# A change to a kernel

A Trainium2 kernel in Tile for eight cores. Each change is traced through the code before it is run; then its result is given, and at the end why.

## The inputs

From the reference program:

~~~python
D_MODEL = 1024
BATCH = 1
SEQ = 1024
DEPTH = 1
HGRN_EXPAND = 128
HGRN_HEADS = D_MODEL // HGRN_EXPAND
HGRN_DK = HGRN_EXPAND
HGRN_DV = D_MODEL // HGRN_HEADS
HGRN_K_WIDTH = HGRN_HEADS * HGRN_DK
HGRN_V_WIDTH = HGRN_HEADS * HGRN_DV
CHUNK = 64
CONV_CH = D_MODEL
CONV_K = 31
D_FF = 2816
FFN_RESIDUAL = 0.5
N_MOD = 9
EPS = 1e-6
IN_SIZES = (HGRN_K_WIDTH, HGRN_K_WIDTH, HGRN_V_WIDTH, HGRN_V_WIDTH, 2 * CONV_CH, D_MODEL, D_MODEL)
IN_WIDTH = sum(IN_SIZES)
IN_SPLITS = tuple(int(s) for s in np.cumsum(IN_SIZES)[:-1])
kernel_name = "hybrid_hgrn2_conformer_macaron_adaln"
_drawn_inputs = setup_float32
def setup_float32(seed: int = 0) -> dict:
    key = jax.random.key(0)
    ks = jax.random.split(key, 24)
    D, L = D_MODEL, DEPTH
    nrm = lambda k, shape, fan_in: jax.random.normal(k, shape, jnp.float32) * (fan_in ** -0.5)
    gain = lambda k, shape: 1.0 + 0.02 * jax.random.normal(k, shape, jnp.float32)
    small = lambda k, shape: 0.02 * jax.random.normal(k, shape, jnp.float32)
    return {
        "x": jax.random.normal(ks[0], (BATCH, SEQ, D), jnp.float32),
        "c": jax.random.normal(ks[1], (BATCH, D), jnp.float32),
        "ada_w": nrm(ks[2], (L, D, N_MOD * D), D),
        "ada_b": small(ks[3], (L, N_MOD * D)),
        "norm_ffn1": gain(ks[4], (L, D)),
        "ffn1_w_in": nrm(ks[5], (L, D, 2 * D_FF), D),
        "ffn1_w_out": nrm(ks[6], (L, D_FF, D), D_FF),
        "norm_mix": gain(ks[7], (L, D)),
        "mix_w_in": nrm(ks[8], (L, D, IN_WIDTH), D),
        "hgrn_lb": 0.1 * jax.random.normal(ks[9], (L + 1, HGRN_K_WIDTH), jnp.float32),
        "hgrn_g": gain(ks[10], (L, HGRN_V_WIDTH)),
        "hgrn_w_o": nrm(ks[11], (L, HGRN_V_WIDTH, D), HGRN_V_WIDTH),
        "conv_w": nrm(ks[12], (L, CONV_K, CONV_CH), CONV_K),
        "conv_b": small(ks[13], (L, CONV_CH)),
        "conv_ln_g": gain(ks[14], (L, CONV_CH)),
        "conv_ln_b": small(ks[15], (L, CONV_CH)),
        "conv_w_o": nrm(ks[16], (L, CONV_CH, D), CONV_CH),
        "mix_w_out": nrm(ks[17], (L, D, D), D),
        "norm_ffn2": gain(ks[18], (L, D)),
        "ffn2_w_in": nrm(ks[19], (L, D, 2 * D_FF), D),
        "ffn2_w_out": nrm(ks[20], (L, D_FF, D), D_FF),
        "norm_final": gain(ks[21], (D,)),
    }
def setup_float32(seed=0):
    import zlib
    import numpy as np
    out = dict(_drawn_inputs(seed))
    spreads = {}
    factors = {'norm_ffn1': 6.824,
     'norm_mix': 7.402,
     'hgrn_lb': 8.0,
     'hgrn_g': 24.258,
     'conv_b': 64.0,
     'conv_ln_g': 64.0,
     'conv_ln_b': 64.0,
     'norm_ffn2': 25.134,
     'norm_final': 7.779}
    for name, (base, spread) in spreads.items():
        noise = np.random.default_rng([zlib.crc32(name.encode()), seed]).standard_normal(out[name].shape)
        drawn = base * np.exp(spread * noise) if base else spread * noise
        out[name] = __import__('jax').numpy.asarray(drawn.astype(out[name].dtype))
    for name, factor in factors.items():
        out[name] = (out[name] * factor).astype(out[name].dtype)
    return out
def setup_inputs():
    return {k: jnp.asarray(v).astype(jnp.bfloat16) for k, v in setup_float32(0).items()}
~~~

## The kernel

This version passes the check below. Lines that stand in the diff are not repeated here, as marked.

~~~python
from concourse import mybir
from concourse.masks import make_identity
from concourse.replica_groups import get_cc_xor_peer_info
ACT = mybir.ActivationFunctionType
ALU = mybir.AluOpType
BF = mybir.dt.bfloat16
F32 = mybir.dt.float32
GROUPS = [list(range(8))]
P = 128
EPS = 1e-6
LB_FLOOR = 4.5e-5
CORES = ("core_a", "core_b", "hbm")
RING = 18
def input_shard_spec():
    return {
        "x": (None, ("core_a", "core_b"), None),
        "ffn1_w_out": (None, "hbm", None),
        "hgrn_lb": (None, CORES),
        "hgrn_g": (None, CORES),
        "conv_w": (None, None, CORES),
        "conv_b": (None, CORES),
    }
def kernel(tc, ins, outs):
    nc = tc.nc
    sync, act, dve, pool, pe = nc.sync, nc.scalar, nc.vector, nc.gpsimd, nc.tensor
    pid = sync.partition_id()
# ... lines 27 to 34 stand in the diff
        return i
    with (
        tc.sbuf_pool(name="const", bufs=1) as cp,
        tc.sbuf_pool(name="ring", bufs=RING) as rp,
        tc.sbuf_pool(name="work", bufs=1) as wp,
        tc.psum_pool(name="psum", bufs=1) as pp,
    ):
        def mm(name="mm"):
            return pp.tile([P, 512], F32, name=name, tag="mm", bufs=6)
        def tp(name="tp"):
            return pp.tile([P, 8, P], BF, name=name, tag="tp", bufs=2)
        def slot(shape, name):
            t = rp.tile([P, 2048], BF, name=name, tag="w")
            v = t[:]
            if len(shape) == 2:
# ... lines 50 to 73 stand in the diff
        pool.memset(ones128[:], 1.0 / 128)
        cmask = cp.tile([P, P], BF, name="cmask")
        pool.memset(cmask[:], 1.0)
        pool.affine_select(out=cmask[:], in_=cmask[:], compare_op=ALU.is_ge, fill=0.0, base=0,
                           pattern=[[1, P]], channel_multiplier=-1)
# ... lines 79 to 201 stand in the diff
        for c in range(11):
            for h in range(2):
                pe.matmul(po[h][:], lhsT=gT[:, c, 128:256], rhs=wo1[c][:, h * 512 : h * 512 + 512], start=(c == 0), stop=(c == 10))
        act.activation(part[:, 0:512], po[0][:], ACT.Copy)
        dve.tensor_copy(part[:, 512:1024], po[1][:])
        with tc.collective(replica_groups=GROUPS, shared_outs=[recv[:]], sems=1, stream="pair") as cc:
            for arm in tc.SwitchCoreId([mybir.EngineType.Pool], n=128):
                peer = get_cc_xor_peer_info(arm.logical, 1, node_id_4=arm.node_id_4)
                cc.remote_dma(recv[:], part[:], remote_sem=cc.sems[0], pid=peer.peer_pid,
# ... lines 211 to 262 stand in the diff
        dve.tensor_scalar(out=lbs[:, 4:5], in0=lbs[:, 1:2], scalar1=0.5, scalar2=0.5, op0=ALU.mult, op1=ALU.add)
        dve.tensor_scalar(out=lbs[:, 4:5], in0=lbs[:, 4:5], scalar1=LB_FLOOR, scalar2=None, op0=ALU.max)
        dve.tensor_add(lbs[:, 5:6], lbs[:, 4:5], lbs[:, 2:3])
# ... lines 266 to 276 stand in the diff
        for h in range(2):
            dve.scalar_tensor_tensor(out=upad[:, 32 + h * 512 : 32 + (h + 1) * 512], in0=H(tub, h), scalar=1.0, in1=proj("ua", h)[:], op0=ALU.add, op1=ALU.mult)
        vt = wp.tile([P, 8, P], BF, name="vt", tag="b2", bufs=15)
        for h in range(2):
            ps = mm("v")
# ... lines 282 to 301 stand in the diff
            d = wp.tile([P, 1024], F32, name=nm, tag="f4", bufs=8)
            dv = d[:].rearrange("p (n l) -> p n l", l=L)
            ref = bv[:, :, at : at + 1].to_broadcast([P, n, L])
            a0, a1_ = (ref, bv) if reverse else (bv, ref)
            dve.tensor_tensor(out=dv, in0=a0, in1=a1_, op=ALU.subtract)
            return d, dv
        eb = W("eb")
        act.activation(eb[:], b[:], ACT.Exp)
        dec = cp.tile([P, 8], F32, name="dec")
        act.activation(dec[:], b[:].rearrange("p (c l) -> p c l", l=P)[:, :, 127], ACT.Exp)
        qh = W("qh")
        dve.tensor_tensor(out=qh[:], in0=qs[:], in1=eb[:], op=ALU.mult)
        ds_, _ = rel(P, 127, "dS", reverse=True)
        ek = wp.tile([P, 1024], BF, name="ek", tag="b2", bufs=15)
        act.activation(ek[:], ds_[:], ACT.Exp)
        kh = W("kh")
        dve.tensor_tensor(out=kh[:], in0=kk[:], in1=ek[:], op=ALU.mult)
        dd, _ = rel(16, 7, "dD")
        eq = wp.tile([P, 1024], BF, name="eq", tag="b2", bufs=15)
        act.activation(eq[:], dd[:], ACT.Exp)
        q0 = W("q0")
        dve.tensor_tensor(out=q0[:], in0=qs[:], in1=eq[:], op=ALU.mult)
        ek0 = wp.tile([P, 1024], BF, name="ek0", tag="b2", bufs=15)
        act.activation(ek0[:], dd[:], ACT.Exp, scale=-1.0)
        k0 = W("k0")
        dve.tensor_tensor(out=k0[:], in0=kk[:], in1=ek0[:], op=ALU.mult)
        att = [mm("att"), mm("att")]
        A = lambda c: att[c // 4][:, (c % 4) * P : (c % 4 + 1) * P]
        for c in range(8):
            pe.matmul(A(c), lhsT=k0[:, c * P : (c + 1) * P], rhs=q0[:, c * P : (c + 1) * P], start=True, stop=True, skip_group_check=True)
        for L in (128, 64, 32):
            Hh = L // 2
            d, dv = rel(L, Hh - 1, f"d{L}")
            e = wp.tile([P, 1024], BF, name=f"e{L}", tag="b2", bufs=15)
            ev = e[:].rearrange("p (n l) -> p n l", l=L)
            act.activation(ev[:, :, Hh:], dv[:, :, Hh:], ACT.Exp)
            act.activation(ev[:, :, :Hh], dv[:, :, :Hh], ACT.Exp, scale=-1.0)
            x = wp.tile([P, 1024], BF, name=f"x{L}", tag="b2", bufs=15)
            xv = x[:].rearrange("p (n l) -> p n l", l=L)
            qv = qs[:].rearrange("p (n l) -> p n l", l=L)
            kv = kk[:].rearrange("p (n l) -> p n l", l=L)
            dve.tensor_tensor(out=xv[:, :, Hh:], in0=qv[:, :, Hh:], in1=ev[:, :, Hh:], op=ALU.mult)
            dve.tensor_tensor(out=xv[:, :, :Hh], in0=kv[:, :, :Hh], in1=ev[:, :, :Hh], op=ALU.mult)
            for c in range(8):
                for m in range(P // L):
                    s0 = m * L
                    base = c * P + s0
                    pe.matmul(A(c)[s0 : s0 + Hh, s0 + Hh : s0 + L], lhsT=x[:, base : base + Hh], rhs=x[:, base + Hh : base + L],
                              start=True, stop=True, skip_group_check=True)
        cm = cmask[:].bitcast(mybir.dt.uint16).unsqueeze(1).to_broadcast([P, 4, P])
        for h in range(2):
            dve.copy_predicated(attS[:, 4 * h : 4 * h + 4, :], cm, att[h][:].rearrange("p (c t) -> p c t", c=4))
        khp = tp("khp")
        for c in range(8):
            pe.transpose(khp[:, c, :], kh[:, c * P : (c + 1) * P], ident[:])
        khT = wp.tile([P, 8, P], BF, name="khT", tag="b2", bufs=15)
        act.activation(khT[:], khp[:], ACT.Copy)
        U = [mm("U"), mm("U")]
        for c in range(7):
            pe.matmul(U[c // 4][:, (c % 4) * P : (c % 4 + 1) * P], lhsT=khT[:, c, :], rhs=vt[:, c, :], start=True, stop=True)
        S = wp.tile([P, 8, P], F32, name="S", tag="f4", bufs=8)
        Sb = wp.tile([P, 8, P], BF, name="Sb", tag="b2", bufs=15)
        for c in range(1, 8):
            u = U[(c - 1) // 4][:, ((c - 1) % 4) * P : ((c - 1) % 4 + 1) * P]
            if c == 1:
                dve.tensor_copy(S[:, 1, :], u)
            else:
                dve.scalar_tensor_tensor(out=S[:, c, :], in0=S[:, c - 1, :], scalar=dec[:, c - 1 : c], in1=u, op0=ALU.mult, op1=ALU.add)
            if c in (3, 7):
                lo = 1 if c == 3 else 4
                pool.tensor_copy(Sb[:, lo : c + 1, :], S[:, lo : c + 1, :])
        oA = W("oA")
        for h in range(2):
            o = mm("o")
            for c in range(4 * h, 4 * h + 4):
                oc = o[:, (c % 4) * P : (c % 4 + 1) * P]
                pe.matmul(oc, lhsT=vt[:, c, :], rhs=attS[:, c, :], start=True, stop=(c == 0))
                if c:
                    pe.matmul(oc, lhsT=Sb[:, c, :], rhs=qh[:, c * P : (c + 1) * P], start=False, stop=True)
            sq = wp.tile([P, 512], BF, name="sq", tag="sq", bufs=2)
            act.activation(sq[:], o[:], ACT.Square)
            ms = mm("ms")
            pe.matmul(ms[:], lhsT=ones128[:], rhs=sq[:], start=True, stop=True)
            rt = wp.tile([P, 512], F32, name="rt", tag="b2", bufs=15)
            act.activation(rt[:], ms[:], ACT.Ln, bias=epst[:])
            act.activation(rt[:], rt[:], ACT.Exp, scale=-0.5)
            dve.tensor_tensor(out=rt[:], in0=rt[:], in1=o[:], op=ALU.mult)
            dve.tensor_tensor(out=H(oA, h), in0=rt[:], in1=H(og, h), op=ALU.mult)
        oall = wp.tile([P, 8, P], BF, name="oall")
# ... lines 391 to 408 stand in the diff
        for c in range(8):
            for h in range(2):
                pe.matmul(ya[h][:], lhsT=oall[:, c, :], rhs=who[c][:, h * 512 : h * 512 + 512], start=(c == 0), stop=(c == 7))
        mg = W("mg", F32, "ta")
        for h in range(2):
            dve.scalar_tensor_tensor(out=H(mg, h), in0=H(tg, h), scalar=1.0, in1=ya[h][:], op0=ALU.add, op1=ALU.mult)
        mu = mm("mu")
        for c in range(8):
            pe.matmul(mu[:, 0:P], lhsT=ones[:], rhs=yall[:, c, :], start=(c == 0), stop=(c == 7))
        yz = wp.tile([P, 8, P], F32, name="yz", tag="f4", bufs=8)
        dve.tensor_tensor(out=yz[:], in0=yall[:], in1=mu[:, 0:P].unsqueeze(1).to_broadcast([P, 8, P]), op=ALU.subtract)
        ysq = wp.tile([P, 8, P], BF, name="ysq", tag="b2", bufs=15)
        act.activation(ysq[:], yz[:], ACT.Square)
        va = mm("va")
        for c in range(8):
            pe.matmul(va[:, 0:P], lhsT=ones[:], rhs=ysq[:, c, :], start=(c == 0), stop=(c == 7))
        lr = cp.tile([P, P], F32, name="lr")
        act.activation(lr[:], va[:, 0:P], ACT.Ln, bias=epst[:])
        act.activation(lr[:], lr[:], ACT.Exp, scale=-0.5)
        dve.tensor_tensor(out=yz[:], in0=yz[:], in1=lr[:].unsqueeze(1).to_broadcast([P, 8, P]), op=ALU.mult)
        ys = wp.tile([P, 8, P], BF, name="ys", tag="b2", bufs=15)
        for c in range(8):
            act.activation(ys[:, c, :], yz[:, c, :], ACT.Silu, bias=lnb[:, c : c + 1], scale=lng[:, c : c + 1])
        yb = [mm("yb"), mm("yb")]
        for c in range(8):
            for h in range(2):
                pe.matmul(yb[h][:], lhsT=ys[:, c, :], rhs=wco[c][:, h * 512 : h * 512 + 512], start=(c == 0), stop=(c == 7))
        mb = W("mb", F32, "tb")
        mgb = W("mgb")
        for h in range(2):
            dve.scalar_tensor_tensor(out=H(mb, h), in0=tg[:, 1024 + h * 512 : 1536 + h * 512], scalar=1.0, in1=yb[h][:], op0=ALU.add, op1=ALU.mult)
            dve.tensor_tensor(out=H(mgb, h), in0=H(mb, h), in1=H(mg, h), op=ALU.add)
        mt = tp("mt")
        for k in range(8):
            pe.transpose(mt[:, k, :], mgb[:, k * P : (k + 1) * P], ident[:])
        mT = wp.tile([P, 8, P], BF, name="mT", tag="b2", bufs=15)
# ... lines 445 to 458 stand in the diff
        for g in range(6):
            fw = 512 if g < 5 else 256
            pss = []
            for s in range(2):
                sl = []
                kper = 2048 // fw
                for k0_ in range(0, 8, kper):
                    v = slot((kper, fw), f"w2_{g}_{s}_{k0_}")
                    lo = s * 2816 + g * 512
                    wdma(v, w2[0, k0_ * P : (k0_ + kper) * P, lo : lo + fw].rearrange("(k p) c -> p k c", p=P))
                    sl.append(v)
                ps = mm("f2")
                for k in range(8):
                    pe.matmul(ps[:, 0:fw], lhsT=h3[:, k, :], rhs=sl[k // kper][:, k % kper, :], start=(k == 0), stop=(k == 7))
                pss.append(ps)
            sa = wp.tile([P, 512], F32, name="sa2", tag="b2", bufs=15)
            act.activation(sa[:, 0:fw], pss[0][:, 0:fw], ACT.Silu)
            gg = wp.tile([P, 512], BF, name="gg2", tag="gg2", bufs=2)
            dve.tensor_tensor(out=gg[:, 0:fw], in0=sa[:, 0:fw], in1=pss[1][:, 0:fw], op=ALU.mult)
            t = tp("g2t")
            nf = fw // P
            for f in range(nf):
                pe.transpose(t[:, f, :], gg[:, f * P : (f + 1) * P], ident[:])
# ... lines 482 to 502 stand in the diff
~~~

## The check

Each version is built for the chip and then run in the instruction-level simulator with its race detector on. The run must end, and the outputs must be finite and agree with the reference within bounds. A version can fail by a data race, a semaphore race, a deadlock, NaN or inf, wrong values, a read of memory that it has not written, or a refusal by the build. The simulator fills memory that was never written with NaN and refuses most reads of bytes that still belong to an earlier tile. Tile gives a tile its slot at its first write; tiles of one tag take their slots in the order in which the code first writes them, while other ready work may be reordered; a deadlock over slots is found when the kernel is built.

## Change 1, to the kernel above

~~~diff
--- before.py
+++ after.py
@@ -27,8 +27,12 @@
     par = sync.snap(pid % 2)
     sync_dep = mybir.DependencyInfo(mybir.DependencyClass.Sync, mybir.DependencyReason.DATA)
     stream = []
-    def wdma(out, src):
+    def after(i, dep):
+        tc.add_manual_dep(i.ins, dep.ins.name, sync_dep, reason="keep the queue free for an exchange")
+    def wdma(out, src, gate=None):
         i = sync.dma_start(out=out, in_=src)
+        if gate is not None:
+            after(i, gate)
         stream.append(i)
         if len(stream) > 3:
             tc.add_manual_dep(i.ins, stream[-4].ins.name, sync_dep, reason="bounded weight queue")
@@ -50,24 +54,140 @@
                 return v.rearrange("p (a b) -> p a b", a=shape[0])
             return v.rearrange("p (a b c) -> p a b c", a=shape[0], b=shape[1])
         adaw = ins["ada_w"]
+        crow = cp.tile([16, P], BF, name="crow")
+        act.dma_start(out=crow[0:8, :], in_=ins["c"][0].rearrange("(k p) -> k p", p=P))
+        act.dma_start(out=crow[8:16, :], in_=ins["norm_ffn1"][0].rearrange("(k p) -> k p", p=P))
+        arow = cp.tile([72, P], BF, name="arow")
+        act.dma_start(out=arow[:], in_=ins["ada_b"][0].rearrange("(k p) -> k p", p=P))
         a1 = wp.tile([P, 8, 256], BF, name="a1", tag="f4", bufs=8)
         sync.dma_start(out=a1[:], in_=adaw[0, :, _ds(pid * 256, 256)].rearrange("(k p) c -> p k c", p=P))
-        prow = cp.tile([83, P], BF, name="prow")
-        act.dma_start(out=prow[0:8, :], in_=ins["c"][0].rearrange("(k p) -> k p", p=P))
         xt = cp.tile([P, 2, 1024], BF, name="xt")
         sync.dma_start(out=xt[:, 0, :], in_=ins["x"][0, _ds(par * P, P), :])
         sync.dma_start(out=xt[:, 1, :], in_=ins["x"][0, _ds(P - par * P, P), :])
-        for n, key in enumerate(("norm_ffn1", "norm_mix", "norm_ffn2", "conv_ln_g", "conv_ln_b")):
-            act.dma_start(out=prow[8 + 8 * n : 16 + 8 * n, :], in_=ins[key][0].rearrange("(k p) -> k p", p=P))
-        act.dma_start(out=prow[48:49, :], in_=ins["hgrn_g"][:, :])
-        act.dma_start(out=prow[49:50, :], in_=ins["conv_b"][:, :])
-        act.dma_start(out=prow[50:52, :], in_=ins["hgrn_lb"][:, :])
-        act.dma_start(out=prow[52:83, :], in_=ins["conv_w"][0])
-        arow = cp.tile([72, P], BF, name="arow")
-        act.dma_start(out=arow[:], in_=ins["ada_b"][0].rearrange("(k p) -> k p", p=P))
-        gfin = cp.tile([P, 1024], BF, name="gfin")
+        epst = cp.tile([P, 1], F32, name="epst")
+        dve.memset(epst[:], EPS)
+        warm = cp.tile([P, 1], F32, name="warm")
+        act.activation(warm[:], epst[:], ACT.Silu)
         ident = cp.tile([P, P], BF, name="ident")
         make_identity(nc, ident[:])
+        mhalf = cp.tile([P, 2], F32, name="mhalf")
+        pool.memset(mhalf[:], -0.5)
+        cs32 = cp.tile([P, 8], F32, name="cs32")
+        cs = cp.tile([P, 8, 2], BF, name="cs")
+        cps = tp("cps")
+        pe.transpose(cps[:, 0, 0:16], crow[:], ident[0:16, 0:16])
+        act.activation(cs32[:], cps[:, 0, 0:8], ACT.Silu)
+        dve.tensor_copy(cs[:, :, 0], cs32[:])
+        dve.tensor_sub(cs[:, :, 1], cs32[:], cs[:, :, 0])
+        nf1_ = cp.tile([P, 8], F32, name="nf1")
+        dve.tensor_copy(nf1_[:], cps[:, 0, 8:16])
+        nf1 = nf1_[:]
+        adab = cp.tile([P, 72], F32, name="adab")
+        aps = tp("aps")
+        pe.transpose(aps[:, 0, 0:72], arow[:], ident[0:72, 0:72])
+        dve.tensor_copy(adab[:], aps[:, 0, 0:72])
+        modT = cp.tile([P, 72], F32, name="modT")
+        modb = cp.tile([P, 72], BF, name="modb")
+        modl = cp.tile([P, 72], BF, name="modl")
+        def modulation(wt, n, base, nm):
+            ps = mm("modps")
+            for i in range(n):
+                for k in range(8):
+                    pe.matmul(ps[:, 2 * i : 2 * i + 2], lhsT=wt[:, k, i * P : (i + 1) * P], rhs=cs[:, k, :],
+                              start=(k == 0), stop=(k == 7))
+            mine = cp.tile([P, n], F32, name=nm + "mine")
+            last = dve.tensor_reduce(out=mine[:], in_=ps[:, 0 : 2 * n].rearrange("p (n t) -> p n t", t=2), op=ALU.add, axis=mybir.AxisListType.X)
+            every = cp.tile([P, 8, n], F32, name=nm + "every")
+            with tc.collective(replica_groups=GROUPS, shared_outs=[every[:]], sems=1) as cc:
+                inc = cc.remote_dma_broadcast_einops(every[:], mine[:], remote_sem=cc.sems[0], repeat="R p f -> S p R f")
+                cc.wait_inc(cc.sems[0], inc, acquire=[every[:]])
+            w = 8 * n
+            dve.tensor_add(modT[:, base : base + w], every[:].rearrange("p r f -> p (r f)"), adab[:, base : base + w])
+            return last
+        m1_sent = modulation(a1, 2, 0, "m1")
+        def scale_of(j, g, nm):
+            a = cp.tile([P, 8], F32, name=nm)
+            dve.scalar_tensor_tensor(out=a[:], in0=modT[:, 8 * j : 8 * j + 8], scalar=1.0, in1=g, op0=ALU.add, op1=ALU.mult)
+            return a
+        def square_sum(xin, acc):
+            junk = wp.tile([P, 1024], BF, name="junk", tag="b2", bufs=15)
+            act.activation(junk[:, 0 : xin.shape[-1]], xin, ACT.Square, scale=1.0 / 32, accum_out=acc)
+        def rms_halves(halves, nm):
+            ss = cp.tile([P, 2], F32, name=nm + "ss")
+            for i, hv in enumerate(halves):
+                square_sum(hv, ss[:, i : i + 1])
+            rs = cp.tile([P, 1], F32, name=nm + "rs")
+            pool.tensor_scalar(out=rs[:], in0=ss[:, 0:1], scalar1=ss[:, 1:2], scalar2=EPS, op0=ALU.add, op1=ALU.add)
+            pool.tensor_tensor(out=rs[:], in0=rs[:], in1=mhalf[:, 0:1], op=ALU.pow)
+            return rs[:]
+        def to_hT(xin, rs, a, j_sh, out, nm):
+            xn = wp.tile([P, 1024], BF, name="xn", tag="b2", bufs=15)
+            for h in range(2):
+                dve.tensor_scalar(out=xn[:, h * 512 : h * 512 + 512], in0=xin[:, h * 512 : h * 512 + 512], scalar1=rs, scalar2=None, op0=ALU.mult)
+            t = tp("hT" + nm)
+            for k in range(8):
+                pe.transpose(t[:, k, :], xn[:, k * P : (k + 1) * P], ident[:])
+            for k in range(8):
+                sh = modT[:, 8 * j_sh + k : 8 * j_sh + k + 1]
+                if k % 2:
+                    act.activation(out(k), t[:, k, :], ACT.Identity, bias=sh, scale=a[:, k : k + 1])
+                else:
+                    dve.tensor_scalar(out=out(k), in0=t[:, k, :], scalar1=a[:, k : k + 1], scalar2=sh, op0=ALU.mult, op1=ALU.add)
+        ssx = cp.tile([P, 2], F32, name="ssx")
+        for i in range(2):
+            square_sum(xt[:, i, :], ssx[:, i : i + 1])
+        pool.tensor_scalar(out=ssx[:], in0=ssx[:], scalar1=EPS, scalar2=None, op0=ALU.add)
+        rsx = cp.tile([P, 2], F32, name="rsx")
+        pool.tensor_tensor(out=rsx[:], in0=ssx[:], in1=mhalf[:], op=ALU.pow)
+        rs_x = [rsx[:, i : i + 1] for i in range(2)]
+        A1 = scale_of(1, nf1, "A1")
+        h1 = wp.tile([P, 8, 256], BF, name="h1", tag="f4", bufs=8)
+        for i in range(2):
+            to_hT(xt[:, i, :], rs_x[i], A1, 0, lambda k, i=i: h1[:, k, i * P : (i + 1) * P], f"1{i}")
+        prow = cp.tile([67, P], BF, name="prow")
+        prm = cp.tile([P, 67], F32, name="prm")
+        gfin = cp.tile([P, 1024], BF, name="gfin")
+        def late_params():
+            for n, key in enumerate(("norm_mix", "norm_ffn2", "conv_ln_g", "conv_ln_b")):
+                sync.dma_start(out=prow[8 * n : 8 + 8 * n, :], in_=ins[key][0].rearrange("(k p) -> k p", p=P))
+            sync.dma_start(out=prow[32:33, :], in_=ins["hgrn_g"][:, :])
+            sync.dma_start(out=prow[33:34, :], in_=ins["conv_b"][:, :])
+            sync.dma_start(out=prow[34:36, :], in_=ins["hgrn_lb"][:, :])
+            sync.dma_start(out=prow[36:67, :], in_=ins["conv_w"][0])
+        w1 = ins["ffn1_w_in"]
+        gT = wp.tile([P, 11, 256], BF, name="gT", tag="gT")
+        a2 = wp.tile([P, 8, 896], BF, name="a2", tag="big")
+        for g in range(6):
+            fw = 256 if g < 5 else 128
+            sl = []
+            for s in range(2):
+                t = rp.tile([P, 2048], BF, name=f"w1_{g}_{s}", tag="w")
+                v = t[:, 0 : 8 * fw].rearrange("p (k c) -> p k c", k=8)
+                wdma(v, w1[0, :, _ds(par * 1408 + (s * 2816 + g * 256), fw)].rearrange("(k p) c -> p k c", p=P),
+                     gate=m1_sent if (g, s) == (0, 1) else None)
+                sl.append(v)
+            if g == 0:
+                late_params()
+            if g == 3:
+                wdma(a2[:], adaw[0, :, _ds(pid * 896 + 2048, 896)].rearrange("(k p) c -> p k c", p=P))
+            for f in range(fw // P):
+                ps = mm("f1")
+                for s in range(2):
+                    for k in range(8):
+                        pe.matmul(ps[:, s * 256 : s * 256 + 256], lhsT=sl[s][:, k, f * P : (f + 1) * P], rhs=h1[:, k, :],
+                                  start=(k == 0), stop=(k == 7))
+                sa = wp.tile([P, 256], F32, name="sa", tag="sa", bufs=3)
+                act.activation(sa[:], ps[:, 0:256], ACT.Silu)
+                dve.tensor_tensor(out=gT[:, 2 * g + f, :], in0=sa[:], in1=ps[:, 256:512], op=ALU.mult)
+            if g == 3:
+                modulation(a2, 7, 16, "m2")
+                dve.tensor_copy(modb[:], modT[:])
+                dve.tensor_sub(modl[:], modT[:], modb[:])
+        pps = tp("pps")
+        pe.transpose(pps[:, 0, 0:67], prow[:], ident[0:67, 0:67])
+        dve.tensor_copy(prm[:], pps[:, 0, 0:67])
+        nmix, nf2, lng, lnb = (prm[:, 8 * n : 8 + 8 * n] for n in range(4))
+        hg, cb = prm[:, 32:33], prm[:, 33:34]
         ones = cp.tile([P, P], BF, name="ones")
         pool.memset(ones[:], 1.0 / 1024)
         ones128 = cp.tile([P, P], BF, name="ones128")
@@ -79,123 +199,54 @@
         smask = cp.tile([P, 8, P], F32, name="smask")
         pool.memset(smask[:], 1.0)
         pool.memset(smask[:, :, 0:1], 0.0)
-        epst = cp.tile([P, 1], F32, name="epst")
-        pool.memset(epst[:], EPS)
-        mhalf = cp.tile([P, 1], F32, name="mhalf")
-        pool.memset(mhalf[:], -0.5)
         attS = cp.tile([P, 8, P], BF, name="attS")
         pool.memset(attS[:], 0.0)
         upad = cp.tile([P, 32 + 1024], BF, name="upad")
         pool.memset(upad[:, 0:32], 0.0)
-        prm = cp.tile([P, 83], F32, name="prm")
-        cs = cp.tile([P, 8], BF, name="cs")
-        cps = tp("cps")
-        pe.transpose(cps[:, 0, 0:8], prow[0:8, :], ident[0:8, 0:8])
-        act.activation(cs[:], cps[:, 0, 0:8], ACT.Silu)
-        pps = tp("pps")
-        pe.transpose(pps[:, 0, 0:83], prow[:, :], ident[0:83, 0:83])
-        dve.tensor_copy(prm[:], pps[:, 0, 0:83])
-        adab = cp.tile([P, 72], F32, name="adab")
-        aps = tp("aps")
-        pe.transpose(aps[:, 0, 0:72], arow[:], ident[0:72, 0:72])
-        dve.tensor_copy(adab[:], aps[:, 0, 0:72])
-        nf1, nmix, nf2, lng, lnb = (prm[:, 8 + 8 * n : 16 + 8 * n] for n in range(5))
-        hg, cb = prm[:, 48:49], prm[:, 49:50]
-        modT = cp.tile([P, 72], F32, name="modT")
-        modb = cp.tile([P, 72], BF, name="modb")
-        def modulation(wt, n, base, nm):
-            ps = mm("modps")
-            for i in range(n):
-                for k in range(8):
-                    pe.matmul(ps[:, i : i + 1], lhsT=wt[:, k, i * P : (i + 1) * P], rhs=cs[:, k : k + 1],
-                              start=(k == 0), stop=(k == 7))
-            mine = cp.tile([P, n], F32, name=nm + "mine")
-            dve.tensor_copy(mine[:], ps[:, 0:n])
-            every = cp.tile([P, 8, n], F32, name=nm + "every")
-            with tc.collective(replica_groups=GROUPS, shared_outs=[every[:]], sems=1) as cc:
-                inc = cc.remote_dma_broadcast_einops(every[:], mine[:], remote_sem=cc.sems[0], repeat="R p f -> S p R f")
-                cc.wait_inc(cc.sems[0], inc, acquire=[every[:]])
-            w = 8 * n
-            dve.tensor_add(modT[:, base : base + w], every[:].rearrange("p r f -> p (r f)"), adab[:, base : base + w])
-        modulation(a1, 2, 0, "m1")
-        def scale_of(j, g, nm):
-            a = cp.tile([P, 8], F32, name=nm)
-            dve.scalar_tensor_tensor(out=a[:], in0=modT[:, 8 * j : 8 * j + 8], scalar=1.0, in1=g, op0=ALU.add, op1=ALU.mult)
-            return a
-        def rms_rows(xin, nm):
-            junk = wp.tile([P, 1024], BF, name="junk", tag="b2", bufs=15)
-            ss = cp.tile([P, 1], F32, name=nm + "ss")
-            act.activation(junk[:], xin, ACT.Square, scale=1.0 / 32, accum_out=ss[:])
-            rs = cp.tile([P, 1], F32, name=nm + "rs")
-            pool.tensor_scalar(out=ss[:], in0=ss[:], scalar1=EPS, scalar2=None, op0=ALU.add)
-            pool.tensor_tensor(out=rs[:], in0=ss[:], in1=mhalf[:], op=ALU.pow)
-            return rs
-        def to_hT(xin, rs, a, j_sh, out, nm):
-            xn = wp.tile([P, 1024], BF, name="xn", tag="b2", bufs=15)
-            dve.tensor_scalar(out=xn[:], in0=xin, scalar1=rs[:], scalar2=None, op0=ALU.mult)
-            t = tp("hT" + nm)
-            for k in range(8):
-                pe.transpose(t[:, k, :], xn[:, k * P : (k + 1) * P], ident[:])
-            for k in range(8):
-                sh = modT[:, 8 * j_sh + k : 8 * j_sh + k + 1]
-                if k % 2:
-                    act.activation(out(k), t[:, k, :], ACT.Identity, bias=sh, scale=a[:, k : k + 1])
-                else:
-                    dve.tensor_scalar(out=out(k), in0=t[:, k, :], scalar1=a[:, k : k + 1], scalar2=sh, op0=ALU.mult, op1=ALU.add)
-        rs_x = [rms_rows(xt[:, i, :], f"x{i}") for i in range(2)]
-        A1 = scale_of(1, nf1, "A1")
-        h1 = wp.tile([P, 8, 256], BF, name="h1", tag="f4", bufs=8)
-        for i in range(2):
-            to_hT(xt[:, i, :], rs_x[i], A1, 0, lambda k, i=i: h1[:, k, i * P : (i + 1) * P], f"1{i}")
-        w1 = ins["ffn1_w_in"]
-        gT = wp.tile([P, 11, 256], BF, name="gT", tag="gT")
-        a2 = wp.tile([P, 8, 896], BF, name="a2", tag="big")
-        for g in range(6):
-            fw = 256 if g < 5 else 128
-            sl = []
-            for s in range(2):
-                t = rp.tile([P, 2048], BF, name=f"w1_{g}_{s}", tag="w")
-                v = t[:, 0 : 8 * fw].rearrange("p (k c) -> p k c", k=8)
-                wdma(v, w1[0, :, _ds(par * 1408 + (s * 2816 + g * 256), fw)].rearrange("(k p) c -> p k c", p=P))
-                sl.append(v)
-            if g == 1:
-                wdma(a2[:], adaw[0, :, _ds(pid * 896 + 2048, 896)].rearrange("(k p) c -> p k c", p=P))
-            for f in range(fw // P):
-                ps = mm("f1")
-                for s in range(2):
-                    for k in range(8):
-                        pe.matmul(ps[:, s * 256 : s * 256 + 256], lhsT=sl[s][:, k, f * P : (f + 1) * P], rhs=h1[:, k, :],
-                                  start=(k == 0), stop=(k == 7))
-                sa = wp.tile([P, 256], F32, name="sa", tag="sa", bufs=3)
-                act.activation(sa[:], ps[:, 0:256], ACT.Silu)
-                dve.tensor_tensor(out=gT[:, 2 * g + f, :], in0=sa[:], in1=ps[:, 256:512], op=ALU.mult)
-        modulation(a2, 7, 16, "m2")
-        dve.tensor_copy(modb[:], modT[:])
+        cd = wp.tile([P, 31, P], BF, name="cd")
+        wh = cp.tile([P, 31], F32, name="wh")
+        dve.tensor_scalar(out=wh[:], in0=prm[:, 36:67], scalar1=0.5, scalar2=None, op0=ALU.mult)
         def gate_rows(j, scale, nm):
             g = cp.tile([P, 1024], BF, name=nm)
             for h in range(2):
                 ps = mm(nm)
                 for k in range(4):
                     q = 8 * j + 4 * h + k
-                    pe.matmul(ps[:, k * P : (k + 1) * P], lhsT=modb[:, q : q + 1].to_broadcast([P, P]), rhs=ident[:], start=True, stop=True)
+                    for n, part_ in enumerate((modb, modl)):
+                        pe.matmul(ps[:, k * P : (k + 1) * P], lhsT=part_[:, q : q + 1].to_broadcast([P, P]), rhs=ident[:], start=(n == 0), stop=(n == 1))
                 dve.tensor_scalar(out=g[:, h * 512 : (h + 1) * 512], in0=ps[:], scalar1=scale, scalar2=None, op0=ALU.mult)
             return g
         gr1 = gate_rows(2, 0.5, "gr1")
-        gr2 = gate_rows(5, 0.5, "gr2")
-        gr3 = gate_rows(8, 0.5, "gr3")
-        def scaled_out_weights(src, nchunk, gate, nm):
+        def scaled_out_weights(src, nchunk, gate, nm, wait=None):
             res = []
             for c in range(0, nchunk, 2):
                 n = min(2, nchunk - c)
                 t = rp.tile([P, 2048], BF, name=f"{nm}{c}", tag="w")
                 v = t[:, 0 : n * 1024].rearrange("p (a b) -> p a b", a=n)
-                wdma(v, src[c * P : (c + n) * P, :].rearrange("(a p) b -> p a b", p=P))
+                wdma(v, src[c * P : (c + n) * P, :].rearrange("(a p) b -> p a b", p=P), gate=wait if c == 0 else None)
                 for a in range(n):
                     if gate is not None:
                         dve.tensor_tensor(out=v[:, a, :], in0=v[:, a, :], in1=gate[:], op=ALU.mult)
                     res.append(v[:, a, :])
             return res
         wo1 = scaled_out_weights(ins["ffn1_w_out"][0], 11, gr1, "wo1")
+        for j in range(31):
+            dve.tensor_scalar(out=cd[:, j, :], in0=ident[:], scalar1=wh[:, j : j + 1], scalar2=None, op0=ALU.mult)
+        wm = ins["mix_w_in"]
+        wgs = []
+        for c in range(4):
+            for kh in range(2):
+                v = slot((4, 512), f"wg{c}{kh}")
+                wdma(v, wm[0, kh * 512 : (kh + 1) * 512, 6144 + c * 512 : 6656 + c * 512].rearrange("(k p) c -> p k c", p=P))
+                wgs.append(v)
+        sync.dma_start(out=gfin[:], in_=ins["norm_final"][:].unsqueeze(0).to_broadcast([P, 1024]))
+        wmix = {}
+        for pair in (("f", "q"), ("i", "ub"), ("ua", "og")):
+            v = slot((2, 8, P), "wm" + pair[0])
+            for n, key in enumerate(pair):
+                off = {"q": 0, "f": 1024, "i": 2048, "og": 3072, "ua": 4096, "ub": 5120}[key]
+                wdma(v[:, n], wm[0, :, _ds(pid * P + off, P)].rearrange("(k p) c -> p k c", p=P))
+                wmix[key] = v[:, n]
         part = wp.tile([P, 1024], BF, name="part", tag="b2", bufs=15)
         recv = wp.tile([P, 1024], BF, name="recv", tag="b2", bufs=15)
         po = [mm("po1"), mm("po1")]
@@ -211,52 +262,42 @@
                               routing_id=peer.peer_routing_id, dma_engine_mask=peer.peer_dma_mask)
             cc.wait_inc(cc.sems[0], 16, acquire=[recv[:]])
         po = [mm("po2"), mm("po2")]
-        for c in range(11):
-            for h in range(2):
-                pe.matmul(po[h][:], lhsT=gT[:, c, 0:128], rhs=wo1[c][:, h * 512 : h * 512 + 512], start=(c == 0), stop=False)
-        for h in range(2):
-            pe.matmul(po[h][:], lhsT=ident[:], rhs=xt[:, 0, h * 512 : h * 512 + 512], start=False, stop=True)
+        for h in range(2):
+            pe.matmul(po[h][:], lhsT=ident[:], rhs=xt[:, 0, h * 512 : h * 512 + 512], start=True, stop=False)
+            for c in range(11):
+                pe.matmul(po[h][:], lhsT=gT[:, c, 0:128], rhs=wo1[c][:, h * 512 : h * 512 + 512], start=False, stop=(c == 10))
         x1 = wp.tile([P, 1024], F32, name="x1", tag="f4", bufs=8)
         for h in range(2):
             dve.tensor_tensor(out=x1[:, h * 512 : h * 512 + 512], in0=po[h][:], in1=recv[:, h * 512 : h * 512 + 512], op=ALU.add)
         A2 = scale_of(4, nmix, "A2")
         A3 = scale_of(7, nf2, "A3")
         h2 = wp.tile([P, 8, P], BF, name="h2", tag="b2", bufs=15)
-        rs1 = rms_rows(x1[:], "r1")
+        rs1 = rms_halves([x1[:, 0:512], x1[:, 512:1024]], "r1")
         to_hT(x1[:], rs1, A2, 3, lambda k: h2[:, k, :], "2")
         hall = wp.tile([P, 8, 8, P], BF, name="hall", tag="big")
         with tc.collective(replica_groups=GROUPS, shared_outs=[hall[:]], sems=1) as cc:
             inc = cc.remote_dma_broadcast_einops(hall[:], h2[:], remote_sem=cc.sems[0], repeat="R p k t -> S p R k t")
             cc.wait_inc(cc.sems[0], inc, acquire=[hall[:]])
-        wm = ins["mix_w_in"]
-        wmix = {}
-        for pair in (("f", "q"), ("i", "ub"), ("ua", "og")):
-            v = slot((2, 8, P), "wm" + pair[0])
-            for n, key in enumerate(pair):
-                off = {"q": 0, "f": 1024, "i": 2048, "og": 3072, "ua": 4096, "ub": 5120}[key]
-                wdma(v[:, n], wm[0, :, _ds(pid * P + off, P)].rearrange("(k p) c -> p k c", p=P))
-                wmix[key] = v[:, n]
         tg = wp.tile([P, 2048], BF, name="tg", tag="f4", bufs=8)
         for c in range(4):
-            sl = []
-            for kh in range(2):
-                v = slot((4, 512), f"wg{c}{kh}")
-                wdma(v, wm[0, kh * 512 : (kh + 1) * 512, 6144 + c * 512 : 6656 + c * 512].rearrange("(k p) c -> p k c", p=P))
-                sl.append(v)
+            sl = wgs[2 * c : 2 * c + 2]
             ps = mm("gg")
             for k in range(8):
                 pe.matmul(ps[:], lhsT=h2[:, k, :], rhs=sl[k // 4][:, k % 4, :], start=(k == 0), stop=(k == 7))
             act.activation(tg[:, c * 512 : (c + 1) * 512], ps[:], ACT.Tanh, scale=0.5)
+        gr2 = gate_rows(5, 0.5, "gr2")
+        gr3 = gate_rows(8, 0.5, "gr3")
         def proj(key, h):
             ps = mm("pj" + key)
             for k in range(8):
-                pe.matmul(ps[:], lhsT=wmix[key][:, k, :], rhs=hall[:, 4 * h : 4 * h + 4, k, :], start=(k == 0), stop=(k == 7))
+                first_proj.append(pe.matmul(ps[:], lhsT=wmix[key][:, k, :], rhs=hall[:, 4 * h : 4 * h + 4, k, :], start=(k == 0), stop=(k == 7)))
             return ps
+        first_proj = []
         def W(name, dt=BF, tag=None):
             return wp.tile([P, 1024], dt, name=name, tag="b2" if dt == BF else "f4", bufs=15 if dt == BF else 8)
         H = lambda t, h: t[:, h * 512 : (h + 1) * 512]
         lbs = cp.tile([P, 8], F32, name="lbs")
-        dve.tensor_sub(lbs[:, 0:1], prm[:, 50:51], prm[:, 51:52])
+        dve.tensor_sub(lbs[:, 0:1], prm[:, 34:35], prm[:, 35:36])
         act.activation(lbs[:, 1:2], lbs[:, 0:1], ACT.Tanh, scale=0.5)
         dve.tensor_scalar(out=lbs[:, 2:3], in0=lbs[:, 1:2], scalar1=-0.25, scalar2=0.25, op0=ALU.mult, op1=ALU.add)
         dve.tensor_scalar(out=lbs[:, 3:4], in0=lbs[:, 2:3], scalar1=-1.0, scalar2=None, op0=ALU.mult)
@@ -266,11 +307,20 @@
         th = W("th", F32, "ta")
         for h in range(2):
             act.activation(H(th, h), proj("f", h)[:], ACT.Tanh, scale=0.5)
-        qs = W("qs")
-        for h in range(2):
-            act.activation(H(qs, h), proj("q", h)[:], ACT.Silu)
+        lf = W("lf", F32, "tb")
+        act.activation(lf[:], th[:], ACT.Ln, scale=lbs[:, 2:3], bias=lbs[:, 5:6])
         kk = W("kk")
         dve.tensor_scalar(out=kk[:], in0=th[:], scalar1=lbs[:, 3:4], scalar2=lbs[:, 2:3], op0=ALU.mult, op1=ALU.add)
+        b = W("b", F32)
+        dve.tensor_tensor_scan(out=b[:], data0=smask[:].rearrange("p a b -> p (a b)"), data1=lf[:], initial=0.0, op0=ALU.mult, op1=ALU.add)
+        def gated(key, out):
+            for h in range(2):
+                ps = proj(key, h)
+                t = wp.tile([P, 512], F32, name="tg" + key, tag="b2", bufs=15)
+                act.activation(t[:], ps[:], ACT.Tanh, scale=0.5)
+                dve.scalar_tensor_tensor(out=H(out, h), in0=t[:], scalar=1.0, in1=ps[:], op0=ALU.add, op1=ALU.mult)
+        qs = W("qs")
+        gated("q", qs)
         tub = W("tub")
         for h in range(2):
             act.activation(H(tub, h), proj("ub", h)[:], ACT.Tanh, scale=0.5)
@@ -282,20 +332,10 @@
             for c in range(4):
                 for k in range(8):
                     pe.matmul(ps[:, c * P : (c + 1) * P], lhsT=hall[:, 4 * h + c, k, :], rhs=wmix["i"][:, k, :], start=(k == 0), stop=(k == 7))
-            act.activation(vt[:, 4 * h : 4 * h + 4, :], ps[:].rearrange("p (c d) -> p c d", c=4), ACT.Copy, scale=float(P) ** -0.5)
+            act.activation(vt[:, 4 * h : 4 * h + 4, :], ps[:].rearrange("p (c d) -> p c d", c=4), ACT.Copy, scale=0.5 * float(P) ** -0.5)
         og = W("og")
-        for h in range(2):
-            act.activation(H(og, h), proj("og", h)[:], ACT.Silu)
-        dve.tensor_scalar(out=og[:], in0=og[:], scalar1=hg, scalar2=None, op0=ALU.mult)
-        cd = wp.tile([P, 31, P], BF, name="cd")
-        wh = cp.tile([P, 31], F32, name="wh")
-        dve.tensor_scalar(out=wh[:], in0=prm[:, 52:83], scalar1=0.5, scalar2=None, op0=ALU.mult)
-        for j in range(31):
-            pool.tensor_scalar(out=cd[:, j, :], in0=ident[:], scalar1=wh[:, j : j + 1], scalar2=None, op0=ALU.mult)
-        lf = W("lf", F32, "tb")
-        act.activation(lf[:], th[:], ACT.Ln, scale=lbs[:, 2:3], bias=lbs[:, 5:6])
-        b = W("b", F32)
-        dve.tensor_tensor_scan(out=b[:], data0=smask[:].rearrange("p a b -> p (a b)"), data1=lf[:], initial=0.0, op0=ALU.mult, op1=ALU.add)
+        gated("og", og)
+        dve.tensor_scalar(out=og[:], in0=og[:], scalar1=hg, scalar2=0.5, op0=ALU.mult, op1=ALU.mult)
         def rel(L, at, nm, reverse=False):
             n = 1024 // L
             bv = b[:].rearrange("p (n l) -> p n l", l=L)
@@ -391,18 +431,18 @@
         oAv = oA[:].rearrange("p (s t) -> p s t", s=8)
         yc = W("yc")
         for h in range(2):
-            ps = mm("cv")
+            ps = pp.tile([P, 512], F32, name="cv", tag="tp", bufs=2)
             for j in range(31):
                 pe.matmul(ps[:], lhsT=cd[:, j, :], rhs=upad[:, 2 + j + 512 * h : 514 + j + 512 * h], start=(j == 0), stop=(j == 30))
             act.activation(H(yc, h), ps[:], ACT.Identity, bias=cb)
         yall = wp.tile([P, 8, P], BF, name="yall")
-        def a2a(dst, src):
-            with tc.collective(replica_groups=GROUPS, shared_outs=[dst[:]], sems=1) as cc:
+        def a2a(dst, src, stream_=None):
+            with tc.collective(replica_groups=GROUPS, shared_outs=[dst[:]], sems=1, stream=stream_) as cc:
                 inc = cc.remote_dma_broadcast_einops(dst[:], src, remote_sem=cc.sems[0], rearrange="R p S f -> S p R f")
                 cc.wait_inc(cc.sems[0], inc, acquire=[dst[:]])
         a2a(oall, oAv)
-        a2a(yall, yc[:].rearrange("p (s t) -> p s t", s=8))
-        who = scaled_out_weights(ins["hgrn_w_o"][0], 8, None, "who")
+        a2a(yall, yc[:].rearrange("p (s t) -> p s t", s=8), "conv")
+        who = scaled_out_weights(ins["hgrn_w_o"][0], 8, None, "who", wait=first_proj[0])
         wco = scaled_out_weights(ins["conv_w_o"][0], 8, None, "wco")
         wmo = scaled_out_weights(ins["mix_w_out"][0], 8, gr2, "wmo")
         ya = [mm("ya"), mm("ya")]
@@ -445,14 +485,14 @@
         dve.tensor_copy(mT[:, 0:4, :], mt[:, 0:4, :])
         act.activation(mT[:, 4:8, :], mt[:, 4:8, :], ACT.Copy)
         pm = [mm("pm"), mm("pm")]
-        for c in range(8):
-            for h in range(2):
+        for h in range(2):
+            for c in range(8):
                 pe.matmul(pm[h][:], lhsT=mT[:, c, :], rhs=wmo[c][:, h * 512 : h * 512 + 512], start=(c == 0), stop=(c == 7))
         x2 = W("x2", F32, "h14")
         for h in range(2):
             dve.tensor_tensor(out=H(x2, h), in0=pm[h][:], in1=H(x1, h), op=ALU.add)
         h3 = wp.tile([P, 8, P], BF, name="h3", tag="b2", bufs=15)
-        rs2 = rms_rows(x2[:], "r2")
+        rs2 = rms_halves([H(x2, 0), H(x2, 1)], "r2")
         to_hT(x2[:], rs2, A3, 6, lambda k: h3[:, k, :], "3")
         w2 = ins["ffn2_w_in"]
         g2T = wp.tile([P, 22, P], BF, name="g2T", tag="gT")
@@ -482,21 +522,32 @@
             act.activation(g2T[:, 4 * g : 4 * g + nf, :], t[:, 0:nf, :], ACT.Copy)
         wo2 = scaled_out_weights(ins["ffn2_w_out"][0], 22, gr3, "wo2")
         po = [mm("po3"), mm("po3")]
-        for c in range(22):
-            for h in range(2):
+        for h in range(2):
+            for c in range(22):
                 pe.matmul(po[h][:], lhsT=g2T[:, c, :], rhs=wo2[c][:, h * 512 : h * 512 + 512], start=(c == 0), stop=(c == 21))
         x3 = W("x3", F32, "tS")
         for h in range(2):
             dve.tensor_tensor(out=H(x3, h), in0=po[h][:], in1=H(x2, h), op=ALU.add)
-        rs3 = rms_rows(x3[:], "r3")
-        act.dma_start(out=gfin[:], in_=ins["norm_final"][:].unsqueeze(0).to_broadcast([P, 1024]))
-        xo = W("xo", BF, "recv")
-        dve.scalar_tensor_tensor(out=xo[:], in0=x3[:], scalar=rs3[:], in1=gfin[:], op0=ALU.mult, op1=ALU.mult)
+        rs3 = rms_halves([H(x3, 0), H(x3, 1)], "r3")
+        xg = W("xg", F32)
+        xo = W("xo", BF)
+        for h in range(2):
+            dve.tensor_tensor(out=H(xg, h), in0=H(x3, h), in1=H(gfin, h), op=ALU.mult)
+        dve.tensor_scalar(out=H(xo, 0), in0=H(xg, 0), scalar1=rs3, scalar2=None, op0=ALU.mult)
+        act.activation(H(xo, 1), H(xg, 1), ACT.Copy, scale=rs3)
         xall = wp.tile([P, 8, 1024], BF, name="xall", tag="big")
-        with tc.collective(replica_groups=GROUPS, shared_outs=[xall[:]], sems=1) as cc:
-            inc = cc.remote_dma_broadcast_einops(xall[:], xo[:], remote_sem=cc.sems[0], repeat="R p f -> S p R f")
-            cc.wait_inc(cc.sems[0], inc, acquire=[xall[:]])
-        sync.dma_start(out=outs[0][0].rearrange("(r p) d -> p r d", p=P), in_=xall[:])
+        with tc.collective(replica_groups=GROUPS, shared_outs=[xall[:]], sems=1, stream="out") as cc:
+            for arm in tc.SwitchCoreId([mybir.EngineType.Pool], n=128):
+                rank = arm.logical % 8
+                if rank == 0:
+                    cc.wait_entry_barrier(synchronizes=[xall[:]])
+                    cc.wait_inc(cc.sems[0], 16 * 7, acquire=[xall[:]])
+                else:
+                    root = get_cc_xor_peer_info(arm.logical, rank, node_id_4=arm.node_id_4)
+                    cc.remote_dma(xall[:, rank, :], xo[:], remote_sem=cc.sems[0], pid=root.peer_pid,
+                                  routing_id=root.peer_routing_id, dma_engine_mask=root.peer_dma_mask)
+        act.dma_start(out=outs[0][0, 0:P, :], in_=xo[:])
+        sync.dma_start(out=outs[0][0, P:1024, :].rearrange("(r p) d -> p r d", p=P), in_=xall[:, 1:8, :])
 def _ds(start, size):
     import concourse.bass as bass
     return bass.ds(start, size)
~~~

### Trace

1. The hunks, in order.
   - `wdma` gains `gate`, a sync dependency on an earlier instruction.
   - The prologue is rebuilt: `crow` (16 rows), `arow`, a hi/lo pair in `cs`, `modl`, a two-column modulation, `rms_halves`, `prow` cut from 83 rows to 67, and late parameter loads on sync. `modulation(a2, ...)` moves inside the loop at g == 3.
   - The `cd` build moves to DVE, `gate_rows` accumulates two terms, and the `wg` and `wm` loads move before the pair exchange.
   - The po2 loop order changes, the `xt` matmul goes first, and `gr2`/`gr3` move later.
   - The `prm` indices shift, `gated` replaces Silu for q and og, and the `lf` and `b` computations move up.
   - `cv` moves to tag "tp", `yall` goes on stream "conv", and `who` is gated.
   - pm and po3 loops are reordered, `xg`/`xo` are split in halves, and the final gather goes to rank 0 only.

2. Prologue indices. `crow` rows 0:8 hold c and 8:16 hold norm_ffn1. One transpose fills `cps[:, 0, 0:16]`; Silu reads 0:8 and `nf1_` copies 8:16. In `late_params`, 4 keys of 8 rows fill 0:32, hgrn_g is 32, conv_b is 33, hgrn_lb is 34:36 and conv_w is 36:67. The readers agree: `hg, cb = prm[:, 32:33], prm[:, 33:34]`, `lbs` uses 34 and 35, and `wh` uses 36:67, which is 31 columns. `nmix, nf2, lng, lnb` follow the key order. Every row is written before the `pps` transpose, which is traced after `late_params`.

3. Modulation. For i = 0 the group writes columns 0:2, for i = 1 columns 2:4, and for i = 6 columns 12:14. Does `start=(k == 0)` of group 1 harm group 0? The Trainium skill's PSUM page says first_mm clears bits of the whole bank, not data; group 0 has all eight products by then and nothing more is added to it. The reduction over t sums hi and lo into `mine`, n columns. The `gate_rows` pair works the same way: part 0 starts, part 1 adds at once, and only then does the next 128-column group start.

4. Gate cycles. Does w1_0_1 wait on something behind it on sync? `m1_sent` is the DVE reduction, needing `a1` (issued earlier on sync) and `cs` (from `act.dma_start`). Neither stands behind the gate. `who` waits on `first_proj[0]`, which needs wm"f" (loaded earlier) and `hall`, whose sender `h2` needs x1 and hence `wo1` and `recv`. These are all earlier. `first_proj = []` is bound before the first call of `proj`.

5. Ring of 18. First writes: w1 12 (0-11), wo1 6 (12-17), wg 8 (18-25), wm 3 (26-28), who 4 (29-32), wco 4 (33-36), wmo 4 (37-40), w2 22 (41-62), wo2 11 (63-73). Trip 18 needs one w1 slot, freed by the f1 matmuls. Trip 28 needs eleven, still w1. Trips 30 to 35 need wo1 slots, freed by po2, which precedes the projections. Trip 36 needs wg0, freed by the tg loop. Trip 47 needs who's first, read by ya. Each release comes from work earlier than the new reader, so no cycle appears. `a2` at g == 3 needs nothing from this ring.

6. PSUM. `cv` is `[P, 512]` F32, 2 KiB, equal to the `[P, 8, P]` BF tile of tag "tp". Banks are 6 + 2 = 8. The two `cv` tiles follow `khp`, released by the `khT` copy, and precede `mt`; the order holds.

7. Gated arithmetic. (tanh(x/2) + 1)·x equals 2·silu(x), so `qs` is doubled. `vt` takes `0.5 * float(P) ** -0.5`, which halves both the attS path and the state path. `og` takes `scalar2=0.5`. Both factors cancel before the norm. Operands are one SBUF and one PSUM tensor, within the one-PSUM-input limit.

8. Space in f4 and b2. Long-lived f4 tiles are x1, tg and b; th and lf die before the d tiles accumulate. At the tail x1, x2, x3 and xg total four of eight. The extra `tgq`/`tgog` tiles in b2 die in one instruction each. SBUF growth is `modl` and small tiles; `cd` existed before under the same pool.

9. rms_halves. Each half adds into its own `ss` column with scale 1/32, hence 1/1024 after squaring. Pool adds column 1 and EPS, then takes the power -0.5. All of it is SBUF, as GpSimd requires. `act.activation(H(xo, 1), ..., scale=rs3)` takes a [P, 1] scale pointer, which the Trainium skill's ScalarE activation page allows whichever table is read.

10. Final gather. Rank r sends `xo` to `xall[:, rank, :]` on logical ^ r, which clears the low three bits and so names rank 0. Seven sends of 16 give 112, equal to `16 * 7`. Row 0 of xall is not sent, and the root writes rows 0:P straight from `xo`; rows 1:8 go from `xall`. On the root every byte read has been written and waited for. Is the slot free when a send lands? `hall` was the tag's previous tile; `shared_outs=[xall[:]]` is the claim, and `wait_entry_barrier(synchronizes=[xall[:]])` ties it in on the non-sending core.

11. Non-root cores. They also run `sync.dma_start(... in_=xall[:, 1:8, :])`, yet no printed line writes their `xall`. The 16384-byte slot last held `hall`, also 16384 bytes. If the simulator's stale-read rule applies there, this is a refusal; if every core's output is compared, the values are wrong too. Against that, Tile sees `shared_outs` as the writer of xall on all cores, and the code plainly treats rank 0's output as the result. Which core's output counts is not in the printed lines, nor is how shared_outs marks the bytes.

12. Weighing. The arithmetic, ring, banks and gates all close. The one open place is the non-root read of `xall`, which would fail as a stale read on every schedule if counted. The riskiest new access on the root is that same read, closed by `cc.wait_inc(cc.sems[0], 16 * 7, acquire=[xall[:]])`. The forecast is a narrow pass, with the stale read as the main alternative.

Verdict before the run: it passes the check (chance of passing: 60 in 100).

### Result

The version read memory that it had not written, or went out of bounds.

~~~text
concourse.bass_interp.WorkerFailure: Worker process crashed during simulation: 2 (exit code 1), 3 (exit code 1), 4 (exit code 1), 5 (exit code 1), 6 (exit code 1), 7 (exit code 1), 8 (exit code 1)
Worker 2 raised RuntimeError: Attempt to read data for sbuf tensor xall_1926 (id: 226) accessed memory that's potentially conflicting with
- hall_891 (line 277, id: 98)
(The other workers' errors are in this exception's `raised`, and on stderr.)
~~~

## Trying a fix

Step 11 found it. The refused read of `xall_1926` (id 226) is the `sync.dma_start` of `xall[:, 1:8, :]`; its slot still holds `hall_891` (id 98, line 277). Workers 2 to 8 failed, likely the seven non-root cores. Only the root may issue that read.

~~~diff
--- before.py
+++ after.py
@@ -548,5 +548,7 @@
                                   routing_id=root.peer_routing_id, dma_engine_mask=root.peer_dma_mask)
         act.dma_start(out=outs[0][0, 0:P, :], in_=xo[:])
-        sync.dma_start(out=outs[0][0, P:1024, :].rearrange("(r p) d -> p r d", p=P), in_=xall[:, 1:8, :])
+        for arm in tc.SwitchCoreId([mybir.EngineType.Pool], n=128):
+            if arm.logical % 8 == 0:
+                pool.dma_start(out=outs[0][0, P:1024, :].rearrange("(r p) d -> p r d", p=P), in_=xall[:, 1:8, :])
 def _ds(start, size):
     import concourse.bass as bass
~~~

Only the core that receives the seven rows now reads them, after the count of 112 that `acquire=[xall[:]]` demands. The other cores take empty arms and read nothing stale. Two risks remain: a plain DMA in an arm of a second switch is not shown elsewhere, and rows 128 to 1023 of a non-root output stay unwritten, which fails if every core's output is compared. The gather's design suggests rank 0 counts. Chance of passing: 62 in 100.

The patched version deadlocked.

~~~text
concourse.bass_interp.DeadlockException: Deadlock detected!
 Core 0 deadlocked waiting for Sem97 (barrier_Pool_Activation_PE_DVE_SP_release), sem=0 is_ge 1 in instruction I-4261
 Core 0 deadlocked waiting for Sem107 (collective_6_88), sem=80 is_ge 112 in instruction I-5686
~~~

### A second try, on top of the first

The stale read is gone, and a fault that it hid now shows: core 0 waits for `collective_6_88` to reach 112 and it stays at 80. The new arms read `xall` only; no printed sender depends on them. The root announces `16 * 7`, yet only 80 arrives: five sends of 16, or seven that do not all add 16. The printed lines give each of the seven other ranks a send, so likely the second, but they print no mask value. The barrier wait on Sem97 likely follows from it. Either way the change's hand-counted gather is at fault, and it also leaves rows 128 to 1023 missing on seven cores. A repair has to supply a count that matches the arrivals. The einops broadcast returns its own `inc` and fills `xall` on each core, so every row can come from it.

~~~diff
--- before.py
+++ after.py
@@ -537,18 +537,8 @@
         act.activation(H(xo, 1), H(xg, 1), ACT.Copy, scale=rs3)
         xall = wp.tile([P, 8, 1024], BF, name="xall", tag="big")
-        with tc.collective(replica_groups=GROUPS, shared_outs=[xall[:]], sems=1, stream="out") as cc:
-            for arm in tc.SwitchCoreId([mybir.EngineType.Pool], n=128):
-                rank = arm.logical % 8
-                if rank == 0:
-                    cc.wait_entry_barrier(synchronizes=[xall[:]])
-                    cc.wait_inc(cc.sems[0], 16 * 7, acquire=[xall[:]])
-                else:
-                    root = get_cc_xor_peer_info(arm.logical, rank, node_id_4=arm.node_id_4)
-                    cc.remote_dma(xall[:, rank, :], xo[:], remote_sem=cc.sems[0], pid=root.peer_pid,
-                                  routing_id=root.peer_routing_id, dma_engine_mask=root.peer_dma_mask)
-        act.dma_start(out=outs[0][0, 0:P, :], in_=xo[:])
-        for arm in tc.SwitchCoreId([mybir.EngineType.Pool], n=128):
-            if arm.logical % 8 == 0:
-                pool.dma_start(out=outs[0][0, P:1024, :].rearrange("(r p) d -> p r d", p=P), in_=xall[:, 1:8, :])
+        with tc.collective(replica_groups=GROUPS, shared_outs=[xall[:]], sems=1) as cc:
+            inc = cc.remote_dma_broadcast_einops(xall[:], xo[:], remote_sem=cc.sems[0], repeat="R p f -> S p R f")
+            cc.wait_inc(cc.sems[0], inc, acquire=[xall[:]])
+        sync.dma_start(out=outs[0][0].rearrange("(r p) d -> p r d", p=P), in_=xall[:])
 def _ds(start, size):
     import concourse.bass as bass
~~~

Each of eight senders adds 2 on every core, so the 16 that `inc` stands for arrives everywhere, and all eight rows of `xall` are written before the sync read. The slot of tag "big" and its size stay as they were. The first kernel passed with these same lines. What remains is a wrong value or a race elsewhere in the change that neither run reached; the trace found its arithmetic closed, so a pass is likelier. Chance of passing: 82 in 100.

The patched version passed the check.

The pass confirms that the restored broadcast closes both the stale read and the short count; the patched version was not run on a chip. It cures them by giving up the gather to rank 0, the stream "out" and the direct store of `xo`, while the rest of the change stays. It does not show why 80 arrived.

## Why change 1 failed

The deciding rule, no read of bytes that still belong to an earlier tile, is the checker's, as the check states. Before the change the broadcast filled every row of `xall` on every core, so the store had data everywhere. On a chip the gather's read would copy old `hall` bytes into the other cores' outputs without a stop.

The second fault has its own rule: a wait for at least a count ends only when that much arrives, and a Tile kernel waits at its end for every count it announced. The root announced more than its peers delivered. The sends pass `dma_engine_mask=root.peer_dma_mask`, so a send likely adds as many as its mask names engines, and not always 16; no mask value is printed. The old broadcast took its count from the `inc` that the call returned.

The trace in hindsight. Step 11 found the very read, the slot's former tile and the right failure, then set it aside with "Tile sees `shared_outs` as the writer of xall on all cores". A declaration puts no bytes into a core's own tile. Its doubt over which core's output counts was irrelevant to the refusal, which comes before any comparison. Step 12 kept that read as the one open place, but made the failure depend on whether it is "counted" and still forecast a pass. The `wait_inc` that it cites cannot help the other cores: it declares a count. After the join those cores have their count padded up to the root's, so their store is let through although no data has come.

Step 10 accepted "Seven sends of 16 give 112" from the constant `16 * 7`. The first try kept that constant and deadlocked at 80, so the sum was wrong. The sends carry `dma_engine_mask=root.peer_dma_mask`, which the step did not weigh; without the mask values the true total could not be recounted, and that was a reason to leave step 10 open. The first run stopped on the read and hid this. Step 12's statement that the arithmetic closes fails with it. The patched version's final exchange has no such constant.

To carry over. When a broadcast to all cores becomes a gather to one, list for each core who writes the receive tile, and check every read left after the join on the cores that now receive nothing. Then check what each send adds to the semaphore before trusting a total written by hand.
